# A change to a kernel

A Trainium2 kernel in raw Bass. Each change is traced through the code before it is run; then its result is given, and at the end why.

## The inputs

From the reference program:

~~~python
D_MODEL = 2048
BATCH = 1
SEQ = 256
DEPTH = 1
CHUNK = 64
EPS = 1e-6
S5_GROUPS = 32
S5_GROUP_DIM = 16
S5_WIDTH = S5_GROUPS * S5_GROUP_DIM
S5_STATE = 64
S5_DT_MIN = 1e-3
S5_DT_MAX = 1e-1
HG_HEADS = 6
HG_DK = 128
HG_DV = 128
HG_KEY_WIDTH = HG_HEADS * HG_DK
HG_WIDTH = HG_HEADS * HG_DV
ML_HEADS = 4
ML_DH = 192
ML_WIDTH = ML_HEADS * ML_DH
ML_CONV = 4
MIX_WIDTH = S5_WIDTH + HG_WIDTH + ML_WIDTH
N_BRANCH = 3
FFN_DIM = 5632
FFN_CONV = 3
IN_WIDTHS = (S5_WIDTH,
             HG_KEY_WIDTH, HG_KEY_WIDTH,
             HG_WIDTH, HG_WIDTH,
             ML_WIDTH, ML_WIDTH, ML_WIDTH,
             ML_HEADS, ML_HEADS,
             N_BRANCH * D_MODEL)
IN_TOTAL = 12040
_first_inputs = first_inputs
_narrow_inputs = first_inputs
MLA_HEADS = 8
Q_LORA = 512
KV_LORA = 512
QK_NOPE = 128
QK_ROPE = 64
V_DIM = 128
ROPE_THETA = 10000.0
Q_BLOCK = 128
DIL_HEADS = 8
DIL_DIM = 128
DIL_PATTERNS = ((128, 1), (512, 4), (2048, 16))
DIL_BLOCK = 64
N_BRANCH_2 = 2
def setup_inputs(seed=0):
    out = dict(first_inputs(seed))
    for name, value in second_inputs(seed + 1).items():
        if name != "x":
            out[name + "_2"] = value
    return out
def setup_inputs(seed=0):
    import zlib
    import numpy as np
    out = dict(_drawn_inputs(seed))
    spreads = {}
    factors = {'g_mix_2': 8.0,
     'b_gate_2': 8.0,
     'g_cq_2': 8.0,
     'w_uq_2': 8.0,
     'g_ckv_2': 8.0,
     'w_ukv_2': 6.286,
     'g_q_nope_2': 8.0,
     'g_q_rope_2': 8.0,
     'g_k_nope_2': 8.0,
     'g_k_rope_2': 8.0,
     'g_q_dil_2': 64.0,
     'g_k_dil_2': 64.0,
     'w_o_mla_2': 6.285,
     'g_ffn_2': 29.765}
    for name, (base, spread) in spreads.items():
        noise = np.random.default_rng([zlib.crc32(name.encode()), seed]).standard_normal(out[name].shape)
        drawn = base * np.exp(spread * noise) if base else spread * noise
        out[name] = __import__('jax').numpy.asarray(drawn.astype(out[name].dtype))
    for name, factor in factors.items():
        out[name] = (out[name] * factor).astype(out[name].dtype)
    return out
~~~

## The kernel

This version passes the check below. Parts that the changes do not touch are left out, as marked.

~~~python
from contextlib import ExitStack
import numpy as np
import concourse.bass as bass
from concourse import mybir
F32 = mybir.dt.float32
R32 = mybir.dt.float32r
I32 = mybir.dt.int32
ALU = mybir.AluOpType
ACT = mybir.ActivationFunctionType
AX = mybir.AxisListType
P = 128
T = 256
TB = T // P
D = 2048
KT = D // P
EPS = 1e-6
RING = 4
UNIT = KT * P
POOL_TURN = 2
AHEAD = 2
# ... lines 21 to 59 left out
class Count:
    def __init__(self, sem):
        self.sem, self.base, self.i, self.per, self.k = sem, 0, None, 0, 0
    def add(self, n=1):
        self.k += n
    def value(self):
        if self.i is None or self.per == 0:
            return self.base + self.k
        return self.i * self.per + (self.base + self.k)
    def enter(self, i, per):
        self.base, self.k, self.i, self.per = self.base + self.k, 0, i, per
    def leave(self, rounds):
        assert self.k == self.per, (self.k, self.per)
        self.base, self.k, self.i, self.per = self.base + self.per * rounds, 0, None, 0
class Units:
    def __init__(self, landed, rounded, lowered, consumed, drained):
        self.pos = 0
        self.landed, self.rounded, self.lowered, self.consumed, self.drained = (
            [Count(s) for s in sems] for sems in (landed, rounded, lowered, consumed, drained))
    def next(self, drained=True, split=False):
        s = self.pos % RING
        self.pos += 1
        self.landed[s].add(16)
        before, free = self.consumed[s].value(), self.drained[s].value()
        self.consumed[s].add()
        if split:
            self.rounded[s].add()
            self.lowered[s].add()
        if drained:
            self.drained[s].add()
        return s, self.landed[s].value(), before, self.consumed[s].value(), free
    def enter(self, i, turns=1, drained=1, split=0):
        self.turns = turns
        for counts, per in ((self.landed, 16), (self.rounded, split), (self.lowered, split),
                            (self.consumed, 1), (self.drained, drained)):
            for c in counts:
                c.enter(i, per * turns)
    def leave(self, n):
        self.pos += (n - 1) * self.turns * RING
        for c in self.landed + self.rounded + self.lowered + self.consumed + self.drained:
            c.leave(n)
# ... lines 101 to 106 stand in the diff
    with ExitStack() as ctx:
        def sb(name, shape, dt=F32):
            return ctx.enter_context(nc.sbuf_tensor(name, shape, dt))
        def alias(name, base, shape, at=0):
            return nc.alloc_sbuf_tensor_at(name, shape, R32, offset=base + at * T * 4)
        ring = sb("ring", [P, RING, UNIT])
        ring_base = nc.sbuf_base - RING * UNIT * 4
        xT = sb("xT", [P, KT, T])
        hT = sb("hT", [P, KT, T])
        hT_base = nc.sbuf_base - KT * T * 4
# ... lines 117 to 119 left out
        w_if = sb("w_if", [P, KT, 8])
        ones = sb("ones", [P, P])
        acol = sb("acol", [P, TB, ML])
# ... lines 123 to 132 left out
        def tiles(at, n):
            assert at + n * T <= ARENA, (at + n * T, ARENA)
            return arena[:, at:at + n * T].rearrange("p (k t) -> p k t", t=T)
        w_low = alias("w_low", ring_base, [P, RING, UNIT])
        w_high = alias("w_high", arena_base, [P, RING, UNIT], 94)
        h_low = alias("h_low", hT_base, [P, KT, T])
        mix_high, mix_low = (alias(f"mix_{n}", arena_base, [P, KT, T], a) for n, a in (("high", 46), ("low", 62)))
        in2_high, in2_low = (alias(f"in2_{n}", arena_base, [P, KT, T], a) for n, a in (("high", 34), ("low", 50)))
# ... lines 141 to 146 left out
        VN = arena[:, 34 * T:46 * T].rearrange("p (b h c) -> p b h c", b=TB, c=P)
# ... lines 148 to 154 left out
        HK, HPR, HX1 = tiles(W, 6), tiles(W + 6 * T, 6), tiles(W + 12 * T, 6)
        HX0, HF, HQ = MT[:, CX0:CX0 + 6], MT[:, F0:F0 + 6], MT[:, Q0:Q0 + 6]
        PD = tiles(W + 18 * T, 6)
# ... lines 158 to 160 left out
        SR = tiles(W, S5_STATES)
        SI = tiles(OG0 * T, S5_STATES)
        turn_c, turn_s = tiles(W + 16 * T, 4), tiles(W + 20 * T, 4)
        tmp_r, tmp_i = tiles(W + 24 * T, 4), tiles(W + 28 * T, 4)
        GA = tiles(W + 32 * T, 4)
        powers = arena[:, 90 * T:94 * T].rearrange("p (j n a) -> p j n a", j=4, a=S5_SIDE)
        ACTS = tiles(0, FF_TILES)
        cv = tiles(126 * T, 4)
        P2 = tiles(0, 26)
        VD = arena[:, 26 * T:34 * T].rearrange("p (b h c) -> p b h c", b=TB, c=P)
# ... lines 171 to 176 stand in the diff
        QD, KD = P2[:, 10:18], P2[:, 18:26]
        OA = P2[:, 0:8]
        ES = [SQ[:, 0:2], SQ[:, 2:4]]
        PS = [SQ[:, 4:6], SQ[:, 6:8]]
        BS = [MS[:, 0:2], MS[:, 2:4]]
        bank = [ctx.enter_context(nc.psum_tensor(f"bank{i}", [P, 2, T], F32)) for i in range(8)]
        bank_row = [b[:].rearrange("p a t -> p (a t)") for b in bank]
# ... lines 184 to 186 left out
        rounded = [sem(f"unit_rounded{s}") for s in range(RING)]
        lowered = [sem(f"unit_lowered{s}") for s in range(RING)]
        consumed = [sem(f"unit_consumed{s}") for s in range(RING)]
        drained = [sem(f"bank_drained{s}") for s in range(RING)]
# ... lines 191 to 196 left out
        norm_mean, norm_rooted, norm_done = sem("norm_mean"), sem("norm_rooted"), sem("norm_done")
# ... lines 198 to 219 left out
        merged_rounded, merged_lowered = sem("merged_rounded"), sem("merged_lowered")
# ... lines 221 to 229 left out
        def x_tiles():
            return [[(ones[:], hT[:, 4 * g + k]) for g in range(4) for k in range(2)]]
        def all_tiles(sq, n):
            return [[(ones[:], sq[:, k]) for k in range(n)]]
        def picked(h, part=0):
            return pick[:, part, HEADS - 1 - h:2 * HEADS - 1 - h]
        def each_tile(sq, n):
            return [[(picked(k), sq[:, k])] for k in range(n)]
# ... lines 238 to 240 left out
        NORMS = [
            dict(src=xT, sq=hT, ms=xms, rs=xrs, groups=x_tiles(), n=D),
            dict(src=HH, sq=MSQ, rows=ML, n=ML_DH, groups=[
                [(picked(h, 1 + a // 64 if b - a < P else 0), MSQ[:, k]) for k, a, b, _ in PIECES[h]]
                for h in range(ML)]),
            dict(src=HO, sq=HSQ, rows=HG, groups=each_tile(HSQ, HG), n=P),
# ... lines 247 to 254 stand in the diff
            dict(src=KD, sq=SQ, rows=HEADS, groups=each_tile(SQ, HEADS), n=P),
            dict(src=QN, sq=SQ, rows=HEADS, groups=each_tile(SQ, HEADS), n=P),
            dict(src=QR, sq=SQ[:, 0:4], ms=MS[:, 0:2], rs=RS[:, 0:2], n=64,
                 groups=[[(blk32, SQ[:, g]), (blk32, SQ[:, 2 + g])] for g in range(2)]),
            dict(src=KN, sq=SQ, rows=HEADS, groups=each_tile(SQ, HEADS), n=P),
            dict(src=xT, sq=hT, ms=xms, rs=xrs, groups=x_tiles(), n=D),
        ]
        @block.sync
        def _(sp):
            units = Units(landed, rounded, lowered, consumed, drained)
# ... lines 265 to 267 left out
            def load(src, cols=UNIT):
                s, _, before, _, _ = units.next(False)
                if not isinstance(before, int) or before > 0:
                    sp.wait_ge(consumed[s], before)
                sp.dma_start(ring[:, s, 0:cols], src).then_inc(landed[s], 16)
# ... lines 273 to 315 left out
            for b in range(2):
                sp.wait_ge(down_drained[b], 1 + 2 * KT // 2)
# ... lines 318 to 320 left out
        def _(pe):
            units = Units(landed, rounded, lowered, consumed, drained)
            down_free = [Count(s) for s in down_drained]
# ... lines 324 to 326 left out
            def mm(o, lhsT, rhs, first=True, last=True):
                return nc.tensor.matmul(o, lhsT, rhs, start=first, stop=last)
            def take():
                s, there, _, _, _ = units.next(False)
                pe.wait_ge(landed[s], there)
                return s
            def unit(body):
                s, there, _, _, free = units.next()
                pe.wait_ge(landed[s], there)
                if not isinstance(free, int) or free > 0:
                    pe.wait_ge(drained[s], free)
                body(s).then_inc(consumed[s], 1)
            def unit_split(body):
                s, _, _, _, free = units.next(split=True)
                pe.wait_ge(lowered[s], units.lowered[s].value())
                if not isinstance(free, int) or free > 0:
                    pe.wait_ge(drained[s], free)
                body(s).then_inc(consumed[s], 1)
            def rounds(n, body):
                with pe.Fori(0, n) as i:
                    units.enter(i)
                    for j in range(RING):
                        unit(body)
                units.leave(n)
# ... lines 351 to 361 left out
            def project_split(high, low, waits=None):
# ... lines 363 to 370 left out
            def after_norm(high, low):
# ... lines 372 to 380 left out
                    if k == 12:
                        pe.wait_ge(h_lowered_vector, 2 * n + 2)
                unit_split(project_split(high, low, waits))
            def project(s):
# ... lines 385 to 396 stand in the diff
            x_sums = [0]
            def sum_squares():
                n = NORMS[norm[0]]
                norm[0] += 1
                if n["src"] is xT:
                    x_sums[0] += 4
                    for k, (one, sq) in enumerate(n["groups"][0]):
                        if k % 2 == 0:
                            pe.wait_ge(x_paired, x_sums[0] - 3 + k // 2)
                        last = mm(bank[4][:, 0], one, sq, k == 0, k == 7)
# ... lines 407 to 409 left out
                if "rows" in n:
                    parts = [x for parts in n["groups"] for x in parts]
                    for k, (one, sq) in enumerate(parts):
                        last = mm(bank[4][0:HEADS, 0], one, sq, k == 0, k == len(parts) - 1)
# ... lines 414 to 427 left out
            def rows_back():
                pe.wait_ge(norm_done, norm[0])
            def banks_back():
                pe.wait_ge(norm_mean, norm[0])
            def down(acts_before):
                pe.wait_ge(acts_lowered, acts_before + SPLIT_UP)
                with pe.Fori(0, 8) as i:
# ... lines 435 to 437 left out
                    for b in range(2):
                        pe.wait_ge(down_drained[b], down_free[b].value())
                        down_free[b].add()
                        for q in range(4):
                            s, _, _, _, _ = units.next(False, split=True)
                            pe.wait_ge(lowered[s], units.lowered[s].value())
# ... lines 444 to 449 left out
                            last.then_inc(consumed[s], 1)
                units.leave(8)
                for c in down_free:
                    c.leave(8)
            pe.wait_ge(ones_set, 1)
            sum_squares()
# ... lines 456 to 462 stand in the diff
                for k in range(KT):
                    last = mm(bank[7][0:ML, g], w_if[:, k, g * ML:(g + 1) * ML], hT[:, k], k == 0, k == KT - 1)
            last.then_inc(if_summed, 1)
            pe.wait_ge(conv_act, 1)
            for part in range(2):
# ... lines 468 to 470 left out
                for h in range(ML):
                    for o, q0, q1, e in PIECES[h]:
                        for n, (k, _, _, _) in enumerate(PIECES[h]):
                            c = (2 * h + n) * ML_DH + e
                            last = mm(bank[4 + o // 2][q0:q1, o % 2], ring[:, s, c:c + q1 - q0], CA[:, k],
                                      n == 0, n == 1)
                last.then_inc(consumed[s], 1)
            rounds(1, project)
# ... lines 479 to 549 left out
            pe.wait_ge(norm_done, 3)
            for n in range(S5_STATES):
# ... lines 552 to 555 left out
                if n == S5_STATES - 1:
                    last.then_inc(consumed[sre], 1)
                last = mm(bank[4 + n % 4][:, 1], ring[:, sim_, c], MT[:, U0 + n // 4])
                last.then_inc(consumed[sim_] if n == S5_STATES - 1 else s5_fed, 1)
            rounds(6, project)
            cre, cim = take(), take()
            for f in range(S5_TILES):
                pe.wait_ge(s5_states, f + 1)
                for part, (slot, st) in enumerate(((cre, SR), (cim, SI))):
# ... lines 565 to 567 left out
                    if f == S5_TILES - 1:
                        last.then_inc(consumed[slot], 1)
# ... lines 570 to 575 left out
            last.then_inc(consumed[s], 1)
            Y = [MT[:, U0 + k] for k in range(4)] + [HQ[:, k] for k in range(6)] + [MT[:, O0 + k] for k in range(6)]
            def branches(s):
                for o, lo, hi in ((bank[s][:, 0], 0, 4), (bank[s][:, 1], 4, 10), (bank[4 + s][:, 0], 10, 16)):
                    for k in range(lo, hi):
                        last = mm(o, ring[:, s, k * P:(k + 1) * P], Y[k], k == lo, k == hi - 1)
                return last
            pe.wait_ge(s5_done, 1)
            rounds(4, branches)
            drained_all()
            pe.wait_ge(merged_lowered, KT)
# ... lines 587 to 591 left out
            rounds_split(21, project_split(up_high, h_low))
            down(0)
            sum_squares()
            banks_back()
            sum_squares()
# ... lines 597 to 604 stand in the diff
            def latent(src):
                def body(s):
                    for o in range(4):
                        for k in range(4):
                            c = (o * 4 + k) * P
                            last = mm(bank[s if o < 2 else 4 + s][:, o % 2], ring[:, s, c:c + P], src[:, k],
                                      k == 0, k == 3)
                    return last
                return body
            def latent_tokens(s):
                for b in range(TB):
                    for k in range(4):
# ... lines 617 to 625 stand in the diff
                unit(latent_tokens)
            drained_all()
            for j in range(6):
                sum_squares()
                unit(project)
# ... lines 631 to 637 left out
            pe.wait_ge(norm_done, 14)
            def scores(h):
                if h >= 2:
                    pe.wait_ge(at_exp, h - 1)
                for b in range(TB):
# ... lines 643 to 681 left out
            pe.wait_ge(merged_lowered, 2 * KT)
# ... lines 683 to 691 left out
        def _(act):
            units = Units(landed, rounded, lowered, consumed, drained)
# ... lines 694 to 696 left out
            def link(ins):
                ins.then_inc(act_chain, 1)
                chain.add()
                act.wait_ge(act_chain, chain.value())
            def drain(body):
                s, _, _, there, _ = units.next()
                act.wait_ge(consumed[s], there)
                body(s).then_inc(drained[s], 1)
            def rounds(n, body, split=0):
                with act.Fori(0, n) as i:
                    units.enter(i)
                    if split:
                        ahead.enter(i, drained=0, split=1)
                    for j in range(RING):
                        if split:
                            round_weights(UNIT)
                        drain(lambda s: body(s, i * RING + j))
                units.leave(n)
                if split:
                    ahead.leave(n)
            ahead = Units(landed, rounded, lowered, consumed, drained)
            def round_weights(cols):
                s, there, _, _, _ = ahead.next(False, split=True)
                act.wait_ge(landed[s], there)
                A(w_high[:, s, 0:cols], ring[:, s, 0:cols], ACT.Copy).then_inc(rounded[s], 1)
            def round_rounds(n, cols):
                with act.Fori(0, n) as i:
                    ahead.enter(i, drained=0, split=1)
                    for j in range(RING):
                        round_weights(cols)
                ahead.leave(n)
            splits = [0]
            def round_input(high):
                for g in range(4):
# ... lines 731 to 737 stand in the diff
                A(high[:, bass.ds(n, 1)], hT[:, bass.ds(n, 1)], ACT.Copy).then_inc(merged_rounded, 1)
            def merge(high):
                with act.Fori(0, 3) as i:
                    units.enter(i)
                    for j in range(RING):
                        round_merged(i * RING + j, high)
                units.leave(3)
                ahead.skip(units.pos + RING - ahead.pos, False)
                for j in range(RING):
                    if j >= RING - AHEAD:
                        round_weights(UNIT)
                    round_merged(3 * RING + j, high)
            def skip(n, turns=1, kept=True):
                units.skip(n * RING * turns, kept)
            def square():
                n = NORMS[norm[0]]
                norm[0] += 1
                if norm[0] > 1:
                    if norm[0] - 1 == 5:
                        act.wait_ge(norm_summed, 5)
                    else:
                        act.wait_ge(norm_done, norm[0] - 1)
                if n["src"] is xT:
                    for g in range(4):
# ... lines 762 to 766 left out
                        A(hT[:, c], xT[:, c], ACT.Square).then_inc(x_squared, 1)
                    return
                A(n["sq"], n["src"], ACT.Square).then_inc(norm_squared, 1)
            def root():
# ... lines 771 to 774 left out
                else:
                    m, r = ((n[k][:] if n[k] in (xms, xrs) else n[k]) for k in ("ms", "rs"))
                A(r, m, ACT.Sqrt).then_inc(norm_rooted, 1)
            def drained_all():
                for s, n in units.all_drained():
                    act.wait_ge(s, n)
            square()
            root()
            for j in range(AHEAD):
# ... lines 784 to 791 stand in the diff
            A(s5c[:, 0], vec[:, c:c + S5_STATES], ACT.Exp).then_inc(s5_fn, 1)
            act.wait_ge(s5_arg, 1)
            A(s5c[:, 7], s5c[:, 1], ACT.Exp)
            act.wait_ge(lb_arg, 1)
# ... lines 796 to 808 stand in the diff
                if j < AHEAD:
                    round_weights(UNIT)
                drain(lambda s: A(MT[:, Q0 + 2 * RING + j], bank[s][:, 0], ACT.Silu))
            def gates(at, n):
                def body(s, m):
                    if isinstance(m, int):
                        return A(G[:, at + m], bank[s][:, 0], ACT.Sigmoid)
                    return A(G[:, bass.ds(m + at, 1)], bank[s][:, 0:1], ACT.Sigmoid)
                rounds(n, body)
            def gate(n):
                drain(lambda s: A(G[:, n], bank[s][:, 0], ACT.Sigmoid))
# ... lines 820 to 824 left out
            for dst, scale in ((QH, 1.0), (KH, ML_DH ** -0.5)):
                s, _, _, there, _ = units.next(False)
                act.wait_ge(consumed[s], there)
# ... lines 828 to 866 left out
            _s, _, _, last_fed, _ = units.next(False)
            for n in range(S5_STATES):
                if n < S5_STATES - 1:
                    act.wait_ge(s5_fed, n + 1)
                else:
                    act.wait_ge(consumed[_s], last_fed)
                A(SR[:, n], bank[4 + n % 4][:, 0], ACT.Copy, scale=s5c[:, 11, n:n + 1])
                A(SI[:, n], bank[4 + n % 4][:, 1], ACT.Copy, scale=s5c[:, 11, n:n + 1]).then_inc(s5_scaled, 1)
# ... lines 875 to 881 left out
            s, _, _, there, _ = units.next(False)
            act.wait_ge(consumed[s], there)
# ... lines 884 to 894 left out
            def round_act(n):
                A(acts_high[:, bass.ds(n, 1)], ACTS[:, bass.ds(n, 1)], ACT.Copy).then_inc(acts_rounded, 1)
            def conv_round(i, cols, split):
                for j in range(2):
                    s, _, _, _, free = units.next()
# ... lines 900 to 905 left out
                    if split:
                        act.wait_ge(ff_done, acts.value())
                        round_act(i * 2 + j)
            def conv_rounds(first, n, split):
                with act.Fori(0, n) as i:
                    units.enter(i)
                    ahead.enter(i, drained=0, split=1)
# ... lines 913 to 917 left out
            def last_acts():
                A(acts_high[:, SPLIT_UP:], ACTS[:, SPLIT_UP:], ACT.Copy).then_inc(acts_rounded, 1)
            conv_rounds(0, SPLIT_UP // 2, True)
            conv_rounds(SPLIT_UP // 2, 21 - SPLIT_UP // 2, False)
            conv_round(21, [UNIT] * 2 + [DOWN * P] * 2, False)
# ... lines 923 to 925 left out
            for j in range(2):
                round_weights(DOWN * P)
            for j in range(AHEAD):
                round_weights(UNIT)
            skip(16, kept=False)
            for b in range(2):
                act.wait_ge(down_drained[b], 1 + KT // 2)
            square()
            root()
            square()
            root()
# ... lines 937 to 949 stand in the diff
                    A(a, bank[s][:], ACT.Copy)
                    return A(b, bank[4 + s][:], ACT.Copy)
                return body
            def tokens(j):
                def body(s):
                    A(VM[:, 0, 4 * j:4 * j + 4].rearrange("p h c -> p (h c)"), bank_row[s], ACT.Copy)
                    return A(VM[:, 1, 4 * j:4 * j + 4].rearrange("p h c -> p (h c)"), bank_row[4 + s], ACT.Copy)
                return body
            for dst, j in ((QN, 0), (QN, 1), (QR, 0), (KN, 0), (KN, 1)):
                drain(two_banks(dst[:, 4 * j:4 * j + 2], dst[:, 4 * j + 2:4 * j + 4]))
            for j in range(2):
                drain(tokens(j))
            drained_all()
            def gate2(n):
                drain(lambda s: A(G2[:, n], bank[s][:, 0], ACT.Sigmoid, bias=v("b_gate", n)))
# ... lines 965 to 973 left out
            for h in range(2 * HEADS):
                e, p = ES[h % 2], PS[h % 2]
                if h == HEADS:
                    for g in (0, 1):
                        A(BS[g], band[:, 0:2], ACT.Copy, scale=SLOPES[g]).then_inc(at_bias, 1)
# ... lines 979 to 989 left out
                if HEADS <= h < 2 * HEADS - 2:
                    A(BS[h % 2], band[:, 0:2], ACT.Copy, scale=SLOPES[h + 2 - HEADS]).then_inc(at_bias, 1)
# ... lines 992 to 997 left out
                A(p, bank[6][:], ACT.Copy).then_inc(at_pt, 1)
                act.wait_ge(at_out, h + 1)
                A((OA if h < HEADS else QD)[:, h % HEADS], bank[7][:, 0], ACT.Copy).then_inc(at_kept, 1)
# ... lines 1001 to 1007 left out
            def gate_round(i, cols, split):
                for j in range(2):
                    s, _, _, there, _ = units.next()
                    su, _, _, _, used = units.next()
                    round_weights(cols[2 * j])
                    act.wait_ge(consumed[s], there)
# ... lines 1014 to 1019 left out
            def gate_rounds(first, n, split):
                with act.Fori(0, n) as i:
                    units.enter(i)
                    ahead.enter(i, drained=0, split=1)
# ... lines 1024 to 1035 left out
        def _(dve):
            V = nc.vector
            units = Units(landed, rounded, lowered, consumed, drained)
# ... lines 1039 to 1041 left out
            def link(ins):
                ins.then_inc(dve_chain, 1)
                chain.add()
                dve.wait_ge(dve_chain, chain.value())
# ... lines 1046 to 1049 left out
            ahead = Units(landed, rounded, lowered, consumed, drained)
            def lower_weights(cols):
                s, _, _, _, _ = ahead.next(False, split=True)
                dve.wait_ge(rounded[s], ahead.rounded[s].value())
                tt(w_low[:, s, 0:cols], ring[:, s, 0:cols], w_high[:, s, 0:cols].bitcast(F32), SUB)\
                    .then_inc(lowered[s], 1)
            def lower_rounds(n, cols):
                with dve.Fori(0, n) as i:
                    ahead.enter(i, drained=0, split=1)
# ... lines 1059 to 1062 left out
            def normalise_split(gain, high, low):
                rs = reciprocal_root()
# ... lines 1065 to 1077 left out
                V.tensor_copy(xtmp[:, 0:1], rs[:, 0:1]).then_inc(norm_done, 1)
# ... lines 1079 to 1084 left out
            def reciprocal_root():
# ... lines 1086 to 1093 left out
                ms, rs = (n["ms"][:], n["rs"][:]) if one else (n["ms"], n["rs"])
# ... lines 1095 to 1109 left out
            def row_factors():
# ... lines 1111 to 1114 left out
                ms, rs, tmp = xms[0:n["rows"]], xrs[0:n["rows"]], xtmp[0:n["rows"]]
                V.tensor_scalar(ms, bank[4][0:n["rows"], 0], 1.0 / n["n"], EPS, M, ADD).then_inc(norm_mean, 1)
# ... lines 1117 to 1121 left out
                tt(rs, rs, tmp).then_inc(norm_rows, 1)
# ... lines 1123 to 1125 left out
            def final_norm():
                rs = reciprocal_root()
# ... lines 1128 to 1134 left out
                V.tensor_copy(xtmp[:, 0:1], rs[:, 0:1]).then_inc(norm_done, 1)
# ... lines 1136 to 1138 left out
            def skip(n, kept=True):
                units.skip(n * RING, kept)
# ... lines 1141 to 1163 left out
            reduced(r2, kc, float(np.pi / 2)).then_inc(s5_arg, 1)
# ... lines 1165 to 1216 left out
            link(tt(cr, cr, den))
            link(tt(ci, zi, lr))
            link(tt(t1, am1, li))
            link(tt(ci, ci, t1, SUB))
            link(tt(ci, ci, den))
# ... lines 1222 to 1228 stand in the diff
                link(V.tensor_scalar(o, x, w[3], w[4], M, ADD))
                for j in range(1, 4):
                    last = stt(o[:, j:], x[:, 0:T - j], w[3 - j], o[:, j:], M, ADD)
                    if k < ML_TILES - 1 or j < 3:
# ... lines 1233 to 1239 stand in the diff
            stt(rows[:, 0], rows[:, 3], -1.0, rows[:, 3], M, MAX).then_inc(rows_abs, 1)
            link(V.tensor_scalar(rows[:, 3], rows[:, 3], 0.0, None, MIN))
            dve.wait_ge(rows_log, 1)
            link(tt(rows[:, 3], rows[:, 3], rows[:, 0], SUB))
            link(V.memset(rows[:, 4], 1.0))
# ... lines 1245 to 1248 left out
            units.skip(2, False)
            skip(1)
# ... lines 1251 to 1286 left out
            tt(MT[:, O0:O0 + 6], HH, MT[:, O0:O0 + 6]).then_inc(norm_done, 1)
            dve.wait_ge(norm_done, 2)
# ... lines 1289 to 1311 left out
            for lvl in range(9):
                dve.wait_ge(hg_scored, lvl + 1)
                if lvl == 8:
                    V.tensor_copy(PO[:, 0:4].rearrange("p h c -> p (h c)"), bank_row[4])
                    V.tensor_copy(PO[:, 4:6].rearrange("p h c -> p (h c)"), bank_row[5][:, 0:2 * P]).then_inc(hg_taken, 1)
# ... lines 1317 to 1330 left out
            tt(HQ, HO, MT[:, OG0:OG0 + 6]).then_inc(norm_done, 1)
            dve.wait_ge(norm_done, 3)
# ... lines 1333 to 1376 left out
            s, _, _, there, _ = units.next(False)
            dve.wait_ge(consumed[s], there)
# ... lines 1379 to 1385 left out
            def rounds_split(n, body):
                with dve.Fori(0, n) as i:
                    units.enter(i)
                    ahead.enter(i, drained=0, split=1)
                    for j in range(RING):
                        s, _, _, there, _ = units.next()
                        lower_weights(UNIT)
                        dve.wait_ge(consumed[s], there)
# ... lines 1394 to 1403 left out
            def gated(parts):
                def body(i):
                    for j in range(RING):
                        s, _, _, there, _ = units.next()
                        if i is None and j >= RING - AHEAD:
                            lower_weights(UNIT)
                        dve.wait_ge(consumed[s], there)
# ... lines 1411 to 1427 left out
            def down(after):
                def turn(i, cols):
                    for b in range(2):
                        for q in range(4):
                            s, _, _, there, _ = units.next(False)
                            if cols[4 * b + q]:
                                lower_weights(cols[4 * b + q])
                        dve.wait_ge(consumed[s], there)
# ... lines 1436 to 1438 left out
                with dve.Fori(0, 7) as i:
                    units.enter(i, turns=2, drained=0)
                    ahead.enter(i, turns=2, drained=0, split=1)
# ... lines 1442 to 1455 left out
            def conv_pairs(i, cols):
                for j in range(2):
                    for half in range(2):
                        s, _, _, there, free = units.next()
# ... lines 1460 to 1463 left out
                        dve.wait_ge(consumed[s], there)
# ... lines 1465 to 1473 left out
                    dve.wait_ge(silu_pair, pairs.value())
                    tt(ACTS[:, bass.ds(i * 2 + j, 1)], cv[:, 2 * j:2 * j + 1], cv[:, 2 * j + 1:2 * j + 2])\
                        .then_inc(ff_done, 1)
            with dve.Fori(0, 21) as i:
                units.enter(i)
                ahead.enter(i, drained=0, split=1)
                chain.enter(i, 8)
                pairs.enter(i, 2)
                conv_pairs(i, [UNIT] * RING)
            units.leave(21)
            ahead.leave(21)
            chain.leave(21)
            pairs.leave(21)
            conv_pairs(21, [UNIT] * 2 + [DOWN * P] * 2)
            down(UNIT)
            for b in range(2):
                dve.wait_ge(down_drained[b], 1 + KT // 2)
            final_norm()
            dve.wait_ge(norm_done, 5)
            normalise_split("g_mix", in2_high, in2_low)
# ... lines 1494 to 1506 stand in the diff
            def rope(x1, x2, n):
                c, s = cos.broadcast_to([P, n, T]), sin.broadcast_to([P, n, T])
                a, b, c2 = MS[:, 0:n], MS[:, 2:2 + n], MS[:, 4:4 + n]
                link(tt(a, x1, c))
# ... lines 1511 to 1514 left out
                tt(x2, c2, b, ADD).then_inc(norm_done, 1)
            def heads(x, gain):
# ... lines 1517 to 1519 left out
                last.then_inc(norm_done, 1)
            rs = reciprocal_root()
# ... lines 1522 to 1530 left out
            rs = reciprocal_root()
# ... lines 1532 to 1539 left out
            dve.wait_ge(norm_done, 14)
# ... lines 1541 to 1568 left out
            def gate_pairs(i, cols):
                for j in range(2):
                    lower_weights(cols[2 * j])
                    lower_weights(cols[2 * j + 1])
                    sg, _, _, _, gate_free = units.next()
                    s, _, _, there, _ = units.next()
                    dve.wait_ge(consumed[s], there)
                    dve.wait_ge(drained[sg], gate_free + 1)
                    tt(ACTS[:, bass.ds(i * 2 + j, 1)], cv[:, 2 * j:2 * j + 1], bank[s][:, 0:1]).then_inc(drained[s], 1)
            with dve.Fori(0, 21) as i:
                units.enter(i)
                ahead.enter(i, drained=0, split=1)
# ... lines 1581 to 1586 left out
        def _(pool):
            ahead = Units(landed, rounded, lowered, consumed, drained)
            splits, merged, acts = [0], Count(merged_rounded), Count(acts_rounded)
            def lower(low, whole, high):
                return nc.gpsimd.tensor_tensor(low, whole, high.bitcast(F32), ALU.subtract)
            def lower_input(high, low):
                for g in range(2):
                    c = slice(4 * g, 4 * g + 4)
                    pool.wait_ge(h_rounded, 4 * splits[0] + g + 1)
                    lower(low[:, c], hT[:, c], high[:, c]).then_inc(h_lowered_pool, 1)
                splits[0] += 1
            def lower_merged(high):
                with pool.Fori(0, KT) as i:
                    merged.enter(i, 1)
                    merged.add()
                    pool.wait_ge(merged_rounded, merged.value())
                    c = bass.ds(i, 1)
                    lower(h_low[:, c], hT[:, c], high[:, c]).then_inc(merged_lowered, 1)
                merged.leave(KT)
            def lower_round(i, cols, split):
                for j in range(2):
                    if 2 * j == POOL_TURN:
                        ahead.skip(POOL_TURN, False, split=True)
                        s, _, _, _, _ = ahead.next(False, split=True)
                        pool.wait_ge(rounded[s], ahead.rounded[s].value())
                        lower(w_low[:, s, 0:cols], ring[:, s, 0:cols], w_high[:, s, 0:cols]).then_inc(lowered[s], 1)
                        ahead.skip(RING - 1 - POOL_TURN, False, split=True)
                    if split:
                        acts.add()
                        pool.wait_ge(acts_rounded, acts.value())
                        c = bass.ds(i * 2 + j, 1)
                        lower(acts_low[:, c], ACTS[:, c], acts_high[:, c]).then_inc(acts_lowered, 1)
            def lower_conv_ffn():
                for n, split in ((SPLIT_UP // 2, True), (21 - SPLIT_UP // 2, False)):
                    with pool.Fori(0, n) as i:
                        ahead.enter(i, drained=0, split=1)
                        acts.enter(i, 2 * split)
                        lower_round(i, UNIT, split)
                    ahead.leave(n)
# ... lines 1626 to 1628 left out
                pool.wait_ge(acts_rounded, acts.value())
                lower(acts_low[:, SPLIT_UP:], ACTS[:, SPLIT_UP:], acts_high[:, SPLIT_UP:]).then_inc(acts_lowered, 1)
            def lower_acts():
                with pool.Fori(0, SPLIT_UP) as i:
                    acts.enter(i, 1)
                    acts.add()
                    pool.wait_ge(acts_rounded, acts.value())
                    c = bass.ds(i, 1)
                    lower(acts_low[:, c], ACTS[:, c], acts_high[:, c]).then_inc(acts_lowered, 1)
                acts.leave(SPLIT_UP)
# ... lines 1639 to 1651 stand in the diff
_OUT = (P, KT, T)
def kernel(**inputs):
    import concourse.bacc as _bacc
    from concourse.bass_utils import run_bass_kernel_spmd as _run
    arrays = host_layout({k: np.asarray(a) for k, a in inputs.items()})
    nc = _bacc.Bacc("TRN2", target_bir_lowering=False, num_devices=1)
    t = {k: nc.dram_tensor("in_" + k, a.shape, mybir.dt.from_np(a.dtype), kind="ExternalInput").ap()
         for k, a in arrays.items()}
    out = nc.dram_tensor("out", _OUT, F32, kind="ExternalOutput").ap()
    build(nc, t, out)
    r = _run(nc, [{"in_" + k: a for k, a in arrays.items()}], core_ids=[0])
    y = np.asarray(r.results[0]["out"])
    return np.ascontiguousarray(y.transpose(2, 1, 0)).reshape(1, T, D)
def unit_tiles(w, group=1):
# ... lines 1666 to 1671 stand in the diff
def columns(x):
    return x.reshape(-1, P).T
def host_layout(g):
    a = {}
    w = g["w_in"][0]
# ... lines 1677 to 1682 stand in the diff
    for h in range(ML):
        for n, (_, lo, hi, e) in enumerate(PIECES[h]):
            for part in range(2):
                qk[part, lo:hi, h, n] = g["ml_w_qk"][0][h, e:e + hi - lo, part * ML_DH:(part + 1) * ML_DH]
    a["w_qk"] = qk.reshape(2, P, 8 * ML_DH)
    s5b = np.zeros((2, P, S5_STATES, P), np.float32)
    s5c = np.zeros((2, P, S5_STATES, P), np.float32)
# ... lines 1690 to 1696 left out
    a["s5_b"], a["s5_c"] = s5b.reshape(2, P, UNIT), s5c.reshape(2, P, UNIT)
    a["w_glu"] = unit_tiles(g["s5_w_glu"][0], 4)
    a["w_branch"] = unit_tiles(g["w_branch"][0])
    a["w_out"] = unit_tiles(g["w_out"][0])
    swap = np.stack([np.arange(FF_TILES), FF_TILES + np.arange(FF_TILES)], axis=1).ravel()
    a["w_up"] = unit_tiles(g["ffn_w_up"][0])[swap]
    a["w_down"] = down_tiles(g["ffn_w_down"][0])
# ... lines 1704 to 1709 stand in the diff
    ukv = g["w_ukv_2"][0].reshape(512, HEADS, 256)
    vals = ukv[:, :, 128:].reshape(4, P, 2, 512).transpose(2, 1, 0, 3).reshape(2, P, UNIT)
    a["w_ukv"] = np.concatenate([unit_tiles(ukv[:, :, 0:128].reshape(512, -1), 4), vals], axis=0)
    a["w_mix2"] = unit_tiles(np.concatenate([g["w_o_mla_2"][0], g["w_o_dil_2"][0]], axis=0))
    a["w_o2"] = unit_tiles(g["w_o_2"][0])
    a["w_up2"] = unit_tiles(g["w_gate_up_2"][0])[swap]
    a["w_down2"] = down_tiles(g["w_down_2"][0])
    vec = np.zeros((P, VCOLS), np.float32)
    def put(name, cols, rows=P):
        vec[0:rows, VAT[name]:VAT[name] + cols.shape[1]] = cols
# ... lines 1720 to 1778 left out
~~~

## The check

Each version is built for the chip and then run in the instruction-level simulator with its race detector on. The run must end, and the outputs must be finite and agree with the reference within bounds. A version can fail by a data race, a semaphore race, a deadlock, NaN or inf, wrong values, a read of memory that it has not written, or a refusal by the build. The simulator fills memory that was never written with NaN and refuses most reads of bytes that still belong to an earlier tile.

## Change 1, to the kernel above

~~~diff
--- before.py
+++ after.py
@@ -101,6 +101,14 @@
     def skip(self, n, drained=True, split=False):
         for _ in range(n):
             self.next(drained, split)
+    def token_flags(self, odd):
+        return [(q < 2) == odd for q in range(RING)]
+    def token_banks(self, odd):
+        return [(self.pos + q) % RING for q, kept in enumerate(self.token_flags(odd)) if kept]
+    def skip_tokens(self, groups):
+        for g in range(groups):
+            for kept in self.token_flags(g % 2 == 1):
+                self.next(kept, True)
     def all_drained(self):
         return [(c.sem, c.value()) for c in self.drained]
 def build(nc, t, out):
@@ -171,6 +179,7 @@
         G2 = tiles(34 * T, 32)
         QN, QR, KN = tiles(66 * T, 8), tiles(74 * T, 4), tiles(78 * T, 8)
         VM = arena[:, 86 * T:94 * T].rearrange("p (b h c) -> p b h c", b=TB, c=P)
+        LSQ, LMS, LRS = tiles(78 * T, 4), tiles(82 * T, 1), tiles(83 * T, 1)
         SQ, MS, RS = tiles(94 * T, 8), tiles(102 * T, 8), tiles(110 * T, 8)
         band = tiles(118 * T, 6)
         CQ, CKV, KR = P2[:, 0:4], P2[:, 4:8], P2[:, 8:10]
@@ -247,8 +256,8 @@
             dict(src=xT, sq=hT, ms=xms, rs=xrs, groups=x_tiles(), n=D),
             dict(src=xT, sq=hT, ms=xms, rs=xrs, groups=x_tiles(), n=D),
             dict(src=xT, sq=hT, ms=xms, rs=xrs, groups=x_tiles(), n=D),
-            dict(src=CQ, sq=SQ[:, 0:4], ms=MS[:, 0:1], rs=RS[:, 0:1], groups=all_tiles(SQ, 4), n=512),
-            dict(src=CKV, sq=SQ[:, 0:4], ms=MS[:, 0:1], rs=RS[:, 0:1], groups=all_tiles(SQ, 4), n=512),
+            dict(src=CQ, sq=LSQ, ms=LMS, rs=LRS, groups=all_tiles(LSQ, 4), n=512),
+            dict(src=CKV, sq=LSQ, ms=LMS, rs=LRS, groups=all_tiles(LSQ, 4), n=512),
             dict(src=KR, sq=SQ[:, 0:2], ms=MS[:, 0:1], rs=RS[:, 0:1], n=64,
                  groups=[[(blk32, SQ[:, 0]), (blk32, SQ[:, 1])]]),
             dict(src=QD, sq=SQ, rows=HEADS, groups=each_tile(SQ, HEADS), n=P),
@@ -385,12 +394,21 @@
                 for k in range(KT):
                     last = mm(bank[s][:, 0], ring[:, s, k * P:(k + 1) * P], hT[:, k], k == 0, k == KT - 1)
                 return last
-            def project_tokens(s):
-                for b in range(TB):
-                    for k in range(KT):
-                        last = mm(bank[s][:, b, 0:P], hT[:, k, b * P:(b + 1) * P], ring[:, s, k * P:(k + 1) * P],
-                                  k == 0, k == KT - 1)
-                return last
+            def tokens(odd, high, low):
+                banks = units.token_banks(odd)
+                for s in banks:
+                    pe.wait_ge(drained[s], units.drained[s].value())
+                for q, kept in enumerate(units.token_flags(odd)):
+                    s, _, _, _, _ = units.next(kept, True)
+                    pe.wait_ge(lowered[s], units.lowered[s].value())
+                    for b in range(TB):
+                        o, tok = bank_row[banks[b]], slice(b * P, (b + 1) * P)
+                        for j in range(4):
+                            k, c = 4 * q + j, slice(512 * j, 512 * (j + 1))
+                            mm(o, high[:, k, tok], w_high[:, s, c], k == 0, False)
+                            mm(o, high[:, k, tok], w_low[:, s, c], False, False)
+                            last = mm(o, low[:, k, tok], w_high[:, s, c], False, k == KT - 1)
+                    last.then_inc(consumed[s], 1)
             def drained_all():
                 for s, n in units.all_drained():
                     pe.wait_ge(s, n)
@@ -456,7 +474,8 @@
             after_norm(mix_high, mix_low)
             for j in range(9):
                 unit_split(project_split(mix_high, mix_low))
-            rounds(3, project_tokens)
+            for g in range(3):
+                tokens(g % 2 == 1, mix_high, mix_low)
             rounds_split(6, project_split(mix_high, mix_low))
             pe.wait_ge(cst_landed, 48)
             for g in range(2):
@@ -597,8 +616,9 @@
             after_norm(in2_high, in2_low)
             unit_split(project_split(in2_high, in2_low))
             rounds_split(6, project_split(in2_high, in2_low))
-            rounds(2, project_tokens)
+            tokens(False, in2_high, in2_low)
             sum_squares()
+            tokens(True, in2_high, in2_low)
             banks_back()
             sum_squares()
             banks_back()
@@ -617,9 +637,10 @@
                         last = mm(bank_row[s + 4 * b], CKV[:, k, b * P:(b + 1) * P],
                                   ring[:, s, k * 512:(k + 1) * 512], k == 0, k == 3)
                 return last
-            pe.wait_ge(norm_done, 8)
+            pe.wait_ge(norm_done, 7)
             for j in range(3):
                 unit(latent(CQ))
+            pe.wait_ge(norm_done, 8)
             for j in range(2):
                 unit(latent(CKV))
             for j in range(2):
@@ -731,7 +752,16 @@
                     act.wait_ge(h_scaled, 4 * splits[0] + g + 1)
                     A(high[:, 4 * g:4 * g + 4], hT[:, 4 * g:4 * g + 4], ACT.Copy).then_inc(h_rounded, 1)
                 splits[0] += 1
-            merged = Count(merged_rounded)
+            def tokens(dst, g, split):
+                banks = units.token_banks(g % 2 == 1)
+                for kept in units.token_flags(g % 2 == 1):
+                    s, _, _, there, _ = units.next(kept, True)
+                    if split:
+                        round_weights(UNIT)
+                act.wait_ge(consumed[s], there)
+                for b in range(TB):
+                    A(dst[:, b, 4 * g:4 * g + 4].rearrange("p h c -> p (h c)"), bank_row[banks[b]],
+                      ACT.Copy).then_inc(drained[banks[b]], 1)
             def round_merged(n, high):
                 s, _, _, _, free = units.next()
                 act.wait_ge(drained[s], free + 1)
@@ -784,8 +814,7 @@
                 round_weights(UNIT)
             round_input(mix_high)
             for j in range(10):
-                if j < 10 - AHEAD:
-                    round_weights(UNIT)
+                round_weights(UNIT)
                 drain(lambda s: A(MT[:, U0 + j], bank[s][:, 0], ACT.Copy))
             act.wait_ge(vec_landed, 16)
             c = VAT["log_dt"]
@@ -796,13 +825,8 @@
             A(lb[:, 1], lb[:, 0], ACT.Exp).then_inc(lb_exp, 1)
             A(s5c[:, 8], s5c[:, 4], ACT.Sin)
             A(s5c[:, 9], s5c[:, 6], ACT.Sin).then_inc(s5_fn, 1)
-            rounds(2, lambda s, n: A(VN[:, :, bass.ds(n, 1)].rearrange("p a b c -> p a (b c)"),
-                                     bank[s][:, :, 0:P], ACT.Copy))
-            ahead.skip(12, False)
-            for j in range(RING):
-                if j >= RING - AHEAD:
-                    round_weights(UNIT)
-                drain(lambda s: A(VN[:, :, 2 * RING + j], bank[s][:, :, 0:P], ACT.Copy))
+            for g in range(3):
+                tokens(VN, g, True)
             rounds(3, lambda s, n: A(MT[:, bass.ds(n + F0, 1)], bank[s][:, 0:1], ACT.Sigmoid), split=1)
             rounds(2, lambda s, n: A(MT[:, bass.ds(n + Q0, 1)], bank[s][:, 0:1], ACT.Silu), split=1)
             for j in range(RING):
@@ -937,13 +961,16 @@
             round_input(in2_high)
             rounds(6, lambda s, n: A(P2[:, bass.ds(n, 1)], bank[s][:, 0:1], ACT.Copy), split=1)
             for j in (24, 25):
+                round_weights(UNIT)
                 drain(lambda s: A(P2[:, j], bank[s][:, 0], ACT.Copy))
-            rounds(2, lambda s, n: A(VD[:, :, bass.ds(n, 1)].rearrange("p a b c -> p a (b c)"),
-                                     bank[s][:, :, 0:P], ACT.Copy))
             drained_all()
             square()
+            tokens(VD, 0, True)
             root()
+            for j in range(2):
+                round_weights(UNIT)
             square()
+            tokens(VD, 1, False)
             root()
             def two_banks(a, b):
                 def body(s):
@@ -1222,7 +1249,7 @@
             link(V.tensor_scalar(nci, ci, -1.0, None, M))
             units.skip(10)
             drained_all()
-            ahead.skip(12, False)
+            ahead.skip(12, False, split=True)
             for k in range(ML_TILES):
                 x, o = MT[:, CX0 + k], CA[:, k]
                 w = [v("ml_conv", 5 * k + j) for j in range(5)]
@@ -1233,7 +1260,8 @@
                         link(last)
             last.then_inc(conv_ready, 1)
             lower_rounds(6, UNIT)
-            skip(9)
+            units.skip_tokens(3)
+            skip(6)
             dve.wait_ge(if_summed, 1)
             link(V.tensor_scalar(rows[:, 2], bank[7][0:ML, 0], v("b_ig", 0, ML), None, ADD))
             link(V.tensor_scalar(rows[:, 3], bank[7][0:ML, 1], v("b_fg", 0, ML), None, ADD))
@@ -1494,13 +1522,13 @@
             lower_rounds(6, UNIT)
             skip(6)
             units.skip(2)
-            skip(2)
             drained_all()
             for src, gain in ((CQ, "g_cq"), (CKV, "g_ckv")):
                 rs = reciprocal_root()
                 for k in range(4):
                     last = stt(src[:, k], src[:, k], v(gain, k), rs[:, 0])
                 last.then_inc(norm_done, 1)
+            units.skip_tokens(2)
             units.skip(7)
             drained_all()
             cos, sin = band[:, 4:5], band[:, 5:6]
@@ -1639,13 +1667,23 @@
                 acts.add()
                 pool.wait_ge(acts_rounded, acts.value())
                 lower(acts_low[:, SPLIT_UP:], ACTS[:, SPLIT_UP:], acts_high[:, SPLIT_UP:]).then_inc(acts_lowered, 1)
+            def lower_weights():
+                s, _, _, _, _ = ahead.next(False, split=True)
+                pool.wait_ge(rounded[s], ahead.rounded[s].value())
+                lower(w_low[:, s], ring[:, s], w_high[:, s]).then_inc(lowered[s], 1)
             lower_input(mix_high, mix_low)
+            ahead.skip(10, False, split=True)
+            for j in range(12):
+                lower_weights()
             lower_merged(out_high)
             lower_input(up_high, h_low)
-            for n, split in ((10, True), (12, False), (24, True), (2 + 24 + 2 + 24 + 3 + 16, False), (16 + AHEAD, True)):
+            for n, split in ((24, True), (2 + 24 + 2 + 24 + 3 + 16, False), (16 + AHEAD, True)):
                 ahead.skip(n, False, split)
             lower_conv_ffn()
             lower_input(in2_high, in2_low)
+            ahead.skip(62 + 26, False, split=True)
+            for j in range(8):
+                lower_weights()
             lower_merged(out2_high)
             lower_input(up_high, h_low)
             lower_acts()
@@ -1666,6 +1704,9 @@
     K, N = w.shape
     a = w.reshape(K // P, P, N // P, P).transpose(2, 1, 0, 3).reshape(N // P // group, group, P, K)
     return np.ascontiguousarray(a.transpose(0, 2, 1, 3)).reshape(N // P // group, P, group * K)
+def token_units(w):
+    n = w.shape[1] // 512
+    return np.ascontiguousarray(w.reshape(4, 4, P, n, 512).transpose(3, 0, 2, 1, 4)).reshape(4 * n, P, UNIT)
 def down_tiles(w):
     a = w.reshape(4, DOWN, P, KT, P).transpose(3, 0, 2, 1, 4)
     return np.ascontiguousarray(a).reshape(4 * KT, P, DOWN * P)
@@ -1677,6 +1718,7 @@
     at = np.cumsum([0, 512, 768, 768, 768, 768, 768, 768, 768, 4, 4])
     cut = [w[:, at[n]:at[n + 1]] for n in range(10)]
     a["w_mix"] = unit_tiles(np.concatenate([cut[n] for n in (0, 5, 3, 6, 2, 7, 1, 4)], axis=1))
+    a["w_mix"][10:22] = token_units(np.concatenate([cut[3], cut[6]], axis=1))
     a["w_gates"] = unit_tiles(w[:, at[10]:])
     a["w_if"] = np.ascontiguousarray(w[:, at[8]:at[10]].reshape(KT, P, 8).transpose(1, 0, 2))
     qk = np.zeros((2, P, ML, 2, ML_DH), np.float32)
@@ -1704,6 +1746,7 @@
     w = g["w_in_2"][0]
     x1, x2 = w[:, 1024:1056], w[:, 1056:1088]
     a["w_in2"] = unit_tiles(np.concatenate([w[:, 0:1024], x1, x1, x1, x1, x2, x2, x2, x2, w[:, 1088:]], axis=1))
+    a["w_in2"][26:34] = token_units(w[:, 3136:4160])
     uq = g["w_uq_2"][0].reshape(512, HEADS, 192)
     a["w_uq"] = unit_tiles(np.concatenate([uq[:, :, 0:128].reshape(512, -1), uq[:, :, 128:160].reshape(512, -1),
                                            uq[:, :, 160:192].reshape(512, -1)], axis=1), 4)
~~~

### Trace

1. Hunks in order.
- `Units`: `token_flags`, `token_banks`, `skip_tokens`.
- Buffers: `LSQ, LMS, LRS` at tiles 78..81, 82, 83, used by the CQ and CKV norms instead of `SQ/MS/RS`.
- PE: `tokens` replaces `project_tokens`. Each group has four split units, two full banks and three matmuls per product. `norm_done` waits are 7 then 8.
- Act: `tokens` added, `merged` removed; rounding now runs through the first ten drains, three VN groups, units 24 and 25, and the VD groups.
- DVE: `ahead.skip(12, False, split=True)`; `units.skip_tokens(3)`, `skip(6)`; second part `units.skip_tokens(2)` moved after the latent norms.
- Pool: lowers 12 units, then 8, with new skips.
- Host: `token_units` for `w_mix[10:22]` and `w_in2[26:34]`.

2. Banks and drains. Even flags are [F,F,T,T], odd are [T,T,F,F]. PE position is 10 at the first group, so its slots are 2,3,0,1 and its banks 0,1. The wait is `drained[0] >= 3` and `drained[1] >= 3`, which covers units 8 and 9. Group 1 (pos 14) takes banks 2,3 with wait 2; group 2 (pos 18) takes 0,1 with wait 4. Act runs the same functions from pos 10 and increments `drained[banks[b]]` once per copy. The following `rounds_split(6, ...)` sees drained 5,5,3,3 on both sides. DVE's `units.skip_tokens(3)` plus 24 equals the former 36 units. This closes.

3. PSUM groups. Each bank row is opened by `k == 0` (q=0, j=0, high×high) and closed by `k == KT - 1` with low×high at q=3. The two groups open at once lie in different banks, so neither `first_mm` clears the other. Output is 512 fp32, one bank, as the Trainium skill's PSUM page requires. Operands are the fp32r aliases. Legal.

4. First part, rounding and lowering. Act's `ahead` is 2, then 12 after ten drains, then 24 after twelve token rounds; `units` is 22. The old path gave 10 + 12 + 2 = 24. Round 14 needs landed 14, hence consumed 10, hence Pool's lowering of unit 10, whose rounding came earlier. No cycle. Pool skips 10, lowers 10..21, and `(24, True)` takes it to 46, as before. DVE's next real unit is 22 on slot 2: its `rounded[2]` value counts 2,6,10,14,18,22 = 6, because the skip has `split=True`. PE expects `lowered[2] = 6` there also. Two engines increment `lowered[s]`, but unit 22 can only be rounded after consumed 18, which needs Pool's lowering of 18. Closed by that chain.

5. Second part, positions. Up starts at 133, down at 221, ends at 285. Pool enters the FFN at 135, reaches 223 if the last hidden round advances four, and 62 + 26 takes it to 311, the first token unit (285 + 26). Act: `ahead` 287 before the 24 split drains, 311 after, 313 after units 24 and 25, 317 after group 0, 319 after the two extra rounds. All eight token units are rounded by Act and lowered by Pool: two increments of `rounded` and of `lowered` on every slot.

6. Can Act and PE deadlock around the latent norms? Act squares CQ, rounds 313..316 and waits for consumed 314. PE runs `tokens(False)` before `sum_squares`, so it needs only lowered 311..314. Rounds 317,318 need consumed 313,314. `tokens(True)` then feeds Act's second `tokens`. No cycle.

7. New norm buffers. `w_high` begins at tile 94 and is 32 tiles long, so SQ at 94 would collide with the new rounding; 78..83 does not touch P2 (0..25), VD (26..33), in2 (34..65) or `w_high`. KN (78..85) is written by Act only after consumption of a latent CKV unit, which follows `norm_done >= 8`, the last read of `LRS`. KR's square writes SQ after Act itself waited for consumption of unit 318. Closed.

8. `band` is tiles 118..123, inside `w_high` slot 3 (118..125), and that slot is now rounded for units 315 and earlier token units. Its DMA is in left-out sync lines, and no sync hunk moves it. It cannot be settled here.

9. Is DVE's second-part `rounded` count adjusted as in step 4? Its `lower_weights` waits only with `dve.wait_ge(rounded[s], ahead.rounded[s].value())`, so its `ahead` must count every rounded unit. After `lower_rounds(6, UNIT)` the hunk changes only `units`: `units.skip_tokens(2)` calls `self.next(kept, True)` on `units`, so it adds to `units.rounded`, not to `ahead.rounded`. No changed line advances `ahead` with `split=True` for the eight units.

10. The advance of DVE's `ahead` from 311 to the second up section is in left-out, unchanged lines. In the version that passed, those eight units incremented no `rounded`, so whatever line skips them must have added none for them; otherwise DVE would wait for increments beyond those due. An unchanged fixed or relative skip with `split=False`, like Act's `ahead.skip(units.pos + RING - ahead.pos, False)`, still adds none. Act is immune since it waits on `landed`; PE is immune since its `tokens` counts `split`. DVE is left two short per slot.

11. Consequence. Up2 begins at 319 + 7 + 32 + 16 + 16 = 390, slot 2. Let M be `rounded[2]` before the tokens. The tokens make it M+2, and Act's rounding of 390 makes it M+3. DVE waits for M+1, already met. In the last merge round, `if i is None and j >= RING - AHEAD: lower_weights(UNIT)` precedes the `consumed` wait of that j, so the subtract reads `ring[:, 2]` and `w_high[:, 2]` with nothing ordering it after the load of unit 390 or after Act's copy. Act's copy needs `landed`, which needs consumed 386, and DVE has no wait on `landed`. The same shortfall of two holds for unit 391 and in `gate_pairs`. Its early `then_inc(lowered[s], 1)` would also release PE too soon.

12. Host layout. `token_units` orders (n, quarter), with 4 k-tiles of 512 columns: k = 4q + j, c = 512j. This matches PE. VN heads 4g..4g+3 match columns 512g. The removed `merged` in Act has no visible user.

13. Ranking. Step 11 is a missing order that no schedule supplies: DVE's read of the ring slot and `w_high` against the DMA write and Act's write. Step 8 is only possible, and is also a race. Nothing earlier deadlocks or is refused. The forecast is a data race at the entry to the second feed-forward section, with wrong values behind it; the residual doubt is the hidden `ahead` skip.

Verdict before the run: it fails with a data race (chance of passing: 13 in 100).

### Result

The version read memory that it had not written, or went out of bounds.

~~~text
RuntimeError: Attempt to read data for sbuf tensor w_high_50 (id: 24) accessed memory that's potentially conflicting with
  - arena (line 117, 
~~~

## Trying a fix

Steps 9 to 11 fit: DVE's `ahead` misses two `rounded` increments per slot. At unit 390 it likely reads `w_high` slot 2, tiles 110 to 117, before Act's copy; `RS` wrote there through `arena`, the message's other tensor. The printed message is cut before any engine.

~~~diff
--- before.py
+++ after.py
@@ -1523,4 +1523,5 @@
             skip(6)
             units.skip(2)
+            ahead.skip(2 * RING, False, split=True)
             drained_all()
             for src, gain in ((CQ, "g_cq"), (CKV, "g_ckv")):
~~~

The skip adds two to DVE's `rounded` and `lowered` counts on every slot, so the next unit that DVE lowers on slot 2 waits for M+3. Its length is a multiple of `RING`, so a later fixed skip keeps its slots, and a relative skip absorbs it; DVE waits on no `landed` or `consumed` of `ahead` in the printed lines. The remaining risk is the hidden load of `band` into slot 3 of `w_high` while units 311 and 315 use it. Chance of passing: 76 in 100.

The patched version passed the check.

The run confirms that counting the eight token units closes the reported fault, and it reported nothing on `band`; the patched version was not run on a chip. The patch cures the missing order and gives up no part of the change. The skip could also stand just before `units.skip_tokens(2)`. The try's "At unit 390" is false: the first premature read is for unit 374, also slot 2. The lines that carry DVE's `ahead` from the token units to `w_o2` are left out, and the message names no reader. That those lines count no token rounding is inferred from the earlier version's pass, and the passing patch bears it out.

## Why change 1 failed

The code decides it: `dve.wait_ge(rounded[s], ahead.rounded[s].value())` is the only wait inside DVE's `lower_weights`, and no other printed wait before it covers Act's copy of that unit. Before the change the token units were not rounded, so the count agreed. The next split units are those of `w_o2`, by count 319 + 7 + 32 + 16 = 374. A chip can be harmed: nothing holds the subtract back until Act's copy, so `w_low` can come from stale bytes and `lowered` can rise early.

The trace in hindsight. Steps 9 to 11 found the missing count, but step 13 forecast only a data race from it. None of these steps asked who last wrote slot 2 of `w_high`. Step 7 had noted that "`w_high` begins at tile 94"; a premature read of a slot that the norms had used as scratch is one that the stated check refuses.

Step 11 also began at the wrong unit, and step 13 therefore placed the fault at the entry to the second feed-forward section, one section late. `merge` feeds `lower_merged(out2_high)`, so rounding ahead there is for `w_o2`, units 374 and 375, and the load of 374 needs consumption of 370, not 386. Pool's skip of `16 + AHEAD` before the first feed-forward part shows the 16 split units of `w_out`, the counterpart in the first part. The slots, 2 and 3, and the shortfall of two are the same.

Step 8's doubt about `band` touches no line of the repair; the patched version keeps that layout and the check passed.

To carry over. When a change makes more units increment a shared counting semaphore, advance the expected count of every engine that later waits on it, including engines that do not process those units. Where the early reader uses an alias, check which name last wrote those bytes to tell an unwritten read from a race.
